# A change to a kernel

A Trainium2 kernel in Tile. Each change is traced through the code before it is run; then its result is given, and at the end why.

## The inputs

From the reference program:

~~~python
D_MODEL = 1024
BATCH = 1
SEQ = 256
DEPTH = 2
CONV_CH = D_MODEL // 2
CONV_WIDTH = 31
DIFF_QK_DIM = 64
DIFF_V_DIM = 2 * DIFF_QK_DIM
DIFF_HEADS = D_MODEL // 256
MOBA_HEAD_DIM = 64
MOBA_HEADS = D_MODEL // 128
MOBA_BLOCK = 256
MOBA_TOPK = 3
MOBA_Q_CHUNK = 32
ATTN_Q_BLOCK = 128
D_FF = 4 * D_MODEL
ROPE_THETA = 10000.0
N_BRANCHES = 3
LN_EPS = 1e-5
NEG = -1e30
DEEPNORM_ALPHA = (2.0 * DEPTH) ** 0.25
DEEPNORM_BETA = (8.0 * DEPTH) ** -0.25
COLS_CONV = 2 * CONV_CH
COLS_DIFF_QK = 2 * DIFF_HEADS * DIFF_QK_DIM
COLS_DIFF_V = DIFF_HEADS * DIFF_V_DIM
COLS_MOBA = MOBA_HEADS * MOBA_HEAD_DIM
COLS_GATE = N_BRANCHES * D_MODEL
IN_COLS = COLS_CONV + 2 * COLS_DIFF_QK + COLS_DIFF_V + 3 * COLS_MOBA + COLS_GATE
DEPTH_2 = 1
N_HEADS = 8
HEAD_DIM = 64
ATTN_WIDTH = N_HEADS * HEAD_DIM
KV_RANK = 128
IDX_HEADS = 8
IDX_DIM = 64
TOPK_MAX = 256
Q_BLOCK = 128
CHUNK = 128
GMLP_GROUPS = 4
GMLP_GROUP_DIM = 128
GMLP_WIDTH = GMLP_GROUPS * GMLP_GROUP_DIM
NUM_BUCKETS = 32
def setup_inputs(seed=0):
    out = dict(first_inputs(seed))
    for name, value in second_inputs(seed + 1).items():
        if name != "x":
            out[name + "_2"] = value
    return out
def setup_inputs(seed=0):
    import zlib
    import numpy as np
    out = dict(_drawn_inputs(seed))
    spreads = {}
    factors = {'b_gate': 5.037,
     'conv_b': 4.14,
     'conv_ln_g': 10.295,
     'conv_ln_b': 4.185,
     'lam_q1': 5.681,
     'lam_k1': 2.8,
     'lam_q2': 3.899,
     'lam_k2': 5.542,
     'diff_subln_g': 4.717,
     'b_ff1': 3.237,
     'kv_norm_g_2': 64.0,
     'ln_v_g_2': 162.52,
     'ln_v_b_2': 63.808,
     'b_spatial_2': 143.972,
     'norm1_g_2': 3.248,
     'norm2_g_2': 16.386,
     'router_group_b_2': 20.917,
     'router_expert_b_2': 50.815,
     'final_norm_g_2': 200.0,
     'rel_bias_2': 5.256}
    for name, (base, spread) in spreads.items():
        noise = np.random.default_rng([zlib.crc32(name.encode()), seed]).standard_normal(out[name].shape)
        drawn = base * np.exp(spread * noise) if base else spread * noise
        out[name] = __import__('jax').numpy.asarray(drawn.astype(out[name].dtype))
    for name, factor in factors.items():
        out[name] = (out[name] * factor).astype(out[name].dtype)
    return out
~~~

## The kernel

This version passes the check below. Parts that the changes do not touch are left out, as marked.

~~~python
import math
from contextlib import ExitStack
import numpy as np
import concourse.bass as bass
import concourse.tile as tile
from concourse import mybir
from concourse._compat import with_exitstack
F32 = mybir.dt.float32
F32R = mybir.dt.float32r
BF16 = mybir.dt.bfloat16
I32 = mybir.dt.int32
U32 = mybir.dt.uint32
AF = mybir.ActivationFunctionType
OP = mybir.AluOpType
AX = mybir.AxisListType.X
PSUM = bass.MemoryType.PSUM
T = 256
D = 1024
DEPTH = 2
NEG = -1e30
ALPHA = (2.0 * DEPTH) ** 0.25
CAP = 64
NE = 32
def _tm(w):
    k, n = w.shape
    kk = 2048 // n
    return [w[i * kk * 128:(i + 1) * kk * 128].reshape(kk, 128, n).transpose(1, 0, 2).reshape(128, 2048)
            for i in range(k // (128 * kk))]
def _fm(w):
    k, n = w.shape
    nk = k // 128
# ... lines 32 to 100 left out
def _colpack(p, second):
    parts, off = [], 0
    def put(name, a):
        nonlocal off
        full = np.zeros((128, a.shape[1]), np.float32)
# ... lines 106 to 157 left out
def _constpack():
    parts, off = [], 0
    def put(name, a):
        nonlocal off
        full = np.zeros((128, a.shape[1]), np.float32)
        full[:a.shape[0]] = a
        parts.append(full)
# ... lines 165 to 182 left out
def _pack(inputs):
# ... lines 184 to 186 left out
    return {
# ... lines 188 to 194 left out
        "xt": x.reshape(2, 128, D).transpose(1, 0, 2).reshape(128, 2048),
# ... lines 196 to 198 left out
def net_kernel(ctx: ExitStack, tc: tile.TileContext, ws, wgu, wdn, cols, cols2, rows, cons, xt, xf, out, dbg=None):
    nc = tc.nc
    V, S, G, PE, SP = nc.vector, nc.scalar, nc.gpsimd, nc.tensor, nc.sync
    dbg = dbg or (lambda name, ap: None)
    cp = ctx.enter_context(tc.tile_pool(name="cp", bufs=1))
    wrp = ctx.enter_context(tc.tile_pool(name="wrp", bufs=3))
    sp = ctx.enter_context(tc.tile_pool(name="sp", bufs=2))
    wsp = ctx.enter_context(tc.tile_pool(name="wsp", bufs=6))
    up = ctx.enter_context(tc.tile_pool(name="up", bufs=16))
    pp = ctx.enter_context(tc.tile_pool(name="pp", bufs=2, space=PSUM))
    def U(name, dt=F32):
        return up.tile([128, 1024], dt, tag="u", name=name)
    def B(name, tag, dt=F32):
        return pp.tile([128, 512], dt, tag="tm" if tag == "tm" else "w", name=name, bufs=4)
    def sm(name, n, dt=F32, bufs=None):
        size, nb = next(c for c in ((96, 16), (384, 8), (512, 6)) if n <= c[0])
        t = sp.tile([128, size], dt, tag=f"s{size}", name=name, bufs=nb)
        return t[:, :n]
# ... lines 217 to 228 left out
    G.memset(wt, 0.0)
    oneb = cp.tile([128, 128], BF16, name="oneb")
    V.memset(oneb, 1.0)
    def warm(n):
        ps = B("warm", "w")
        for _ in range(n):
            PE.matmul(ps[:, 0:128], oneb, oneb, start=True, stop=True)
    warm(48)
# ... lines 237 to 247 left out
    ident = con("id", 128)
# ... lines 249 to 253 left out
    def row(name, tile_ap=None):
        o, n = _ROWS[name]
        t = U("row") if tile_ap is None else tile_ap
        SP.dma_start(t[:, :n], bass.AP(tensor=rows.tensor, offset=rows.offset + o, ap=[[0, 128], [1, n]]))
        return t[:, :n]
    def rstd(var, eps, n, scale=None):
        a = sm("rs_a", 16)
        if scale is None:
            V.tensor_scalar(a[:, :n], var, eps, None, op0=OP.add)
        else:
            V.tensor_scalar(a[:, :n], var, scale, eps, op0=OP.mult, op1=OP.add)
        r = sm("rs_r", 16, bufs=4)
        G.tensor_tensor(r[:, :n], a[:, :n], expo[:, :n], op=OP.pow)
        return r[:, :n]
    def rstd_rows(ss, eps):
        r = sm("rs_r", 16)
        G.tensor_tensor(r[:, 1:2], ss, epsd[:, 0:1] if eps == 1e-5 else epsd[:, 1:2], op=OP.add)
        G.tensor_tensor(r[:, 0:1], r[:, 1:2], expo[:, 0:1], op=OP.pow)
        return r[:, 0:1]
    def row32(name):
        r = row(name)
        S.activation(r, r, AF.Copy, scale=32.0)
# ... lines 276 to 278 left out
    ND = len(sources)
    qmap = [(u, r) for u in range(ND) for r in range(sources[u][1])]
    raws, quarts, last_low = {}, {}, []
    LA = 2
    NU0, NU1 = 5, 4
    def load(u):
        if u < ND and u not in raws:
            n = sources[u][1]
            t = wrp.tile([128, 4096], F32, tag="raw", name="raw")
# ... lines 288 to 290 left out
                for r in range(n):
                    if u == 0 and r % 2 == 0:
                        SP.dma_start(X0[r // 2], xf[:, r * 512:(r + 2) * 512])
                    SP.dma_start(t[:, r * 1024:(r + 1) * 1024], sources[u][0][:, r * 1024:(r + 1) * 1024])
            if u == 1:
                SP.dma_start(ct, cons[:, :192])
                SP.dma_start(ct2, cons[:, 192:CW])
                SP.dma_start(pt, cols)
            raws[u] = t
# ... lines 300 to 307 stand in the diff
        raw = raws[u][:, r * 1024:(r + 1) * 1024]
# ... lines 309 to 328 stand in the diff
        xsrc += [wdn[p][:, r * 1024:(r + 1) * 1024] for r in range(4)]
    ring = ["u"] * NU0 + ["b"] * NB + ["r"] * 12 + ["wh", "wl"] * 6 + ["u"] * NU1
    xq = []
    def ahead_x(n):
        while len(xq) < min(n, len(xsrc)):
            i = len(xq)
            j = i % len(ring)
            if ring[j] == "r":
                j -= NU0 + NB
                if j % 4 == 0:
                    state["raw"] = wrp.tile([128, 4096], F32, tag="raw", name="rawx")
                t = state["raw"][:, (j % 4) * 1024:(j % 4 + 1) * 1024]
# ... lines 341 to 347 left out
            xq.append(t)
    def split2(h, l, src, scale=None):
        if scale is None:
            S.activation(h, src, AF.Copy)
            V.tensor_tensor(l, src, h.bitcast(F32), op=OP.subtract)
        else:
            S.activation(h, src, AF.Copy, scale=scale)
            V.scalar_tensor_tensor(l, src, scale, h.bitcast(F32), op0=OP.mult, op1=OP.subtract)
    class FM:
        def __init__(self, n, name):
            self.H = [U(name + "h", F32R) for _ in range(n)]
            self.L = [U(name + "l", F32R) for _ in range(n)]
        def h(self, k):
            return self.H[k // 4][:, (k % 4) * 256:(k % 4 + 1) * 256]
        def l(self, k):
            return self.L[k // 4][:, (k % 4) * 256:(k % 4 + 1) * 256]
    def mm3(o, lh, ll, rh, rl, first, last):
        PE.matmul(o, lh, rh, start=first, stop=False)
        PE.matmul(o, lh, rl, start=False, stop=False)
        PE.matmul(o, ll, rh, start=False, stop=last)
    def dense_fm(x, nt, nk, done, side=None):
        per = 1024 // (nk * 128)
        bank = None
        for q in range(nt // per):
            wh, wl = quarter()
            for j in range(per):
                n = q * per + j
                if n % 2 == 0:
                    bank = B("fm", "fm")
                o = bank[:, (n % 2) * 256:(n % 2 + 1) * 256]
                for k in range(nk):
                    c = (j * nk + k) * 128
                    mm3(o, wh[:, c:c + 128], wl[:, c:c + 128], x.h(k), x.l(k), k == 0, k == nk - 1)
                if n % 2 == 1 or n == nt - 1:
# ... lines 382 to 409 stand in the diff
                if side and k in (3, 5):
                    side()
            done(banks[0], 0)
# ... lines 413 to 437 stand in the diff
                q2.append(quarter())
                for t in range(2):
# ... lines 440 to 447 stand in the diff
            if k < nk - hold:
                for t in range(2):
                    tm_tile(x, banks[t], t, k0 + k, w[0], w[1], first and k == 0, False)
            else:
                qs.append((k, w))
                tm_tile(x, banks[0], 0, k0 + k, w[0], w[1], first and k == 0, k == nk - 1)
        if done:
            done(0)
# ... lines 456 to 496 stand in the diff
        q = [qr[64 * j:64 * j + 64, c] for j in range(2)]
        k = [kr[64 * j:64 * j + 64, c] for j in range(2)]
        mask = mneg3 if sel is None else sel
        for t, kc, masked in ((0, slice(0, 128), True), (1, slice(0, 256), True)) if sel is not None else (
                (0, slice(0, 128), True), (1, slice(0, 128), False), (1, slice(128, 256), True)):
            o = slice(t * 128 + kc.start, t * 128 + kc.stop)
            for j in range(2):
                PE.matmul(ps[j][:, o], q[j][:, t * 128:(t + 1) * 128], k[j][:, kc], start=True, stop=not masked)
            for j in range(2):
# ... lines 506 to 508 left out
    def softmax(src, sums):
        nm = sm("nm", 2, bufs=4)
        V.tensor_reduce(nm[:, 0:1], src[:, 0:128], AX, OP.max, negate=True)
        V.tensor_reduce(nm[:, 1:2], src[:, 128:384], AX, OP.max, negate=True)
        p = sm("pexp", 384, bufs=4)
        S.activation(p[:, 0:128], src[:, 0:128], AF.Exp, bias=nm[:, 0:1], accum_out=sums[:, 0:1])
        S.activation(p[:, 128:384], src[:, 128:384], AF.Exp, bias=nm[:, 1:2], accum_out=sums[:, 1:2])
        return p
    def probs_t(a):
        ps = B("pt", "at")
        PE.transpose(ps[:, 0:128], a[:, 0:128], ident)
        PE.transpose(ps[:, 128:256], a[:, 128:256], ident)
        PE.transpose(ps[:, 256:384], a[:, 256:384], ident)
        at = sm("aT", 384)
        S.activation(at, ps[:, 0:384], AF.Copy)
        return at
    def pv_fm(o, at, v, i):
        v = [[v[:, t * 512 + (2 * i + j) * 64:t * 512 + (2 * i + j + 1) * 64] for t in range(2)] for j in range(2)]
        for oc, t, ac in ((slice(0, 128), 0, slice(0, 128)), (slice(128, 256), 0, slice(128, 256)),
                          (slice(128, 256), 1, slice(256, 384))):
            for j in range(2):
                PE.matmul(o[64 * j:64 * j + 64, oc], v[j][t], at[j][:, ac],
                          start=t == 0, stop=oc.start == 0 or t == 1)
    cosn, sinn = con("cos", 256), con("sin", 256)
    def rope_done(dst, scale):
        rr = {}
        def f(bank, i):
# ... lines 536 to 546 left out
            G.tensor_tensor(r[:, 0:256], t1[:, 0:256], t2[:, 256:512], op=OP.subtract)
            G.tensor_tensor(r[:, 256:512], t1[:, 256:512], t2[:, 0:256], op=OP.add)
# ... lines 549 to 558 left out
    def step(jobs):
        if jobs:
            try:
                next(jobs[0])
            except StopIteration:
                jobs.pop(0)
    def pump_attn(n=1):
        for _ in range(n):
            step(attn_jobs)
    def pump(n=1):
        for _ in range(n):
# ... lines 570 to 572 left out
    RATES = dict(dq=(0, 2), dk=(3, 0), mq=(0, 4), mk=(2, 2), g1=(2, 4), yb=(2, 4), g2=(2, 4),
                 yc=(0, 4), g0=(2, 4), qi=(4, 0), q=(5, 0), u=(5, 0), gb=(4, 0), pb=(4, 0), ga=(4, 0))
    due = [0, 0]
    def pace(name):
        def f():
            for i, jobs in enumerate((side_jobs, attn_jobs)):
# ... lines 579 to 583 left out
    def two(*jobs):
        jobs = list(jobs)
        while jobs:
            for j in list(jobs):
                try:
                    next(j)
                except StopIteration:
                    jobs.remove(j)
                yield
# ... lines 593 to 599 left out
    tabd = tc.dram_tile([8, 128, 256], F32, name="tabd")
    def prepare():
        V.tensor_copy(identb, ident)
# ... lines 603 to 606 left out
        G.memset(expo, -0.5)
        G.memset(epsd[:, 0:1], 1e-5 * D)
        G.memset(epsd[:, 1:2], 1e-6 * D)
# ... lines 610 to 614 left out
        for l in range(DEPTH):
            lr = sm("lamr", 256)
            row(f"lam{l}", lr)
# ... lines 618 to 625 left out
            V.tensor_tensor(lam[:, l:l + 1], le[:, 0:1], le[:, 1:2], op=OP.subtract)
            V.tensor_scalar(sgc[:, l:l + 1], col(f"sg{l}"), 1.0 - li, None, op0=OP.mult)
        G.memset(hpad[:, :, 0:30], 0.0)
    arena, used = cp.tile([128, 704], F32, name="arena"), [0]
    vec = arena[:, 0:384]
    def biases():
        buck = sm("buck", 384)
        SP.dma_start(buck, cons[:, CW:])
        psb = B("vec", "at")
        PE.matmul(psb[0:8, 0:384], col("rel", 0, 8)[0:32], buck[0:32], start=True, stop=True)
        V.tensor_copy(vec[0:8], psb[0:8, 0:384])
    def bands():
        for part, m0 in enumerate((255, 127)):
            o = vec[0:8, 0:384]
            src = bass.AP(tensor=o.tensor, offset=o.offset + m0, ap=[o.ap[0], [-1, 128], [1, 128]])
            SP.dma_start(tabd[:, :, part * 128:(part + 1) * 128], src)
    R = [None, None]
    X = FM(2, "x")
# ... lines 644 to 646 left out
        V.tensor_tensor(X.L[h], X0[h], X.H[h].bitcast(F32), op=OP.subtract)
        split(2 * h)
        split(2 * h + 1)
    late = None
    for l in range(DEPTH):
# ... lines 652 to 658 left out
        dense_v(x, take_v(vd), late=late, n2=512, done2=take_v(vm))
# ... lines 660 to 666 left out
        def diff_job(part, l=l, dq=dq, dk=dk, vd=vd, yb=yb, obd=obd):
            for h in range(part, 4, 2):
                ps = scores(dq, dk, h)
                yield
                sums = sm("dsum", 4)
# ... lines 672 to 682 left out
                at = probs_t(a)
                yield
                if h % 2 == 0:
                    obd[h // 2] = B("dpv", "at")
# ... lines 687 to 690 left out
                PE.matmul(o[:, 0:128], at[:, 0:128], v0, start=True, stop=True)
                PE.matmul(o[:, 128:256], at[:, 128:256], v0, start=True, stop=False)
                PE.matmul(o[:, 128:256], at[:, 256:384], v1, start=False, stop=True)
                yield
                if h % 2 == 0:
                    continue
                c2 = slice((h // 2) * 512, (h // 2 + 1) * 512)
                osb, on, ss = sm("osb", 512), sm("on", 512), sm("oss", 4)
                S.activation(osb, ob, AF.Copy)
                for a in range(4):
                    c = slice(a * 128, (a + 1) * 128)
                    S.activation(on[:, c], osb[:, c], AF.Square, accum_out=ss[:, a:a + 1])
                r = rstd(ss, 1e-5, 4, scale=1.0 / 128)
                yield
                for a in range(4):
                    c = slice(a * 128, (a + 1) * 128)
                    S.activation(on[:, c], osb[:, c], AF.Copy, scale=r[:, a:a + 1])
                yield
                ps = B("ot", "at")
                for a in range(4):
                    PE.transpose(ps[:, a * 128:(a + 1) * 128], on[:, a * 128:(a + 1) * 128], ident)
                split2(yb.H[0][:, c2], yb.L[0][:, c2], ps, scale=sgc[:, l:l + 1])
                yield
        asb = U("asb")
        def take_a(bank, i):
            S.activation(asb[:, i * 512:(i + 1) * 512], bank, AF.Copy, scale=0.5)
# ... lines 717 to 724 left out
        def conv_job(l=l, ya=ya):
            acc = U("cacc")
            for c in range(4):
                o = acc[:, c * 256:(c + 1) * 256]
                V.tensor_scalar(o, hpad[:, c, 0:256], col(f"cw{l}", c * 31), col(f"cb{l}", c), op0=OP.mult, op1=OP.add)
                for j in range(1, 31):
                    V.scalar_tensor_tensor(o, hpad[:, c, j:j + 256], col(f"cw{l}", c * 31 + j), o,
                                           op0=OP.mult, op1=OP.add)
                    if j % 4 == 0:
                        yield
            cn = U("cn")
            for t in range(2):
                ps = B("ct", "at")
                for c in range(4):
                    PE.transpose(ps[:, c * 128:(c + 1) * 128],
                                 acc[:, c * 256 + t * 128:c * 256 + (t + 1) * 128], ident)
# ... lines 741 to 745 left out
                V.tensor_scalar(cn[:, t * 512:(t + 1) * 512], ps, mv[:, 0:1], r, op0=OP.subtract, op1=OP.mult)
                yield
            for hp in range(2):
                ps = B("cb", "at")
                for c2 in range(2):
                    for t in range(2):
                        c = hp * 2 + c2
                        PE.transpose(ps[:, c2 * 256 + t * 128:c2 * 256 + (t + 1) * 128],
                                     cn[:, t * 512 + c * 128:t * 512 + (c + 1) * 128], ident)
                th = sm("cth", 512)
                z = sm("cz", 512)
                for c2 in range(2):
                    c = hp * 2 + c2
                    s = slice(c2 * 256, (c2 + 1) * 256)
# ... lines 760 to 763 left out
                s = slice(hp * 512, (hp + 1) * 512)
                split2(ya.H[0][:, s], ya.L[0][:, s], z)
                yield
        side_jobs.append(conv_job())
        dense_fm(x, 4, 8, rope_done(dq, 0.125), pace("dq"))
        dense_fm(x, 4, 8, rope_done(dk, 1.0), pace("dk"))
        attn_jobs.append(two(diff_job(0), diff_job(1)))
# ... lines 771 to 774 left out
        def moba_job(part, mq=mq, mk=mk, vm=vm, yc=yc, obm=obm):
            for i in range(part, 4, 2):
                ps = scores(mq, mk, i)
                yield
                p = []
                for j in range(2):
                    sums, rc = sm("msum", 2), sm("mrec", 2)
                    p.append(softmax(ps[j], sums))
                    V.reciprocal(rc, sums)
                    for t, c in ((0, slice(0, 128)), (1, slice(128, 384))):
                        S.activation(p[j][:, c], p[j][:, c], AF.Copy, scale=rc[:, t:t + 1])
                    yield
                at = []
                for j in range(2):
                    at.append(probs_t(p[j]))
                    yield
                if i % 2 == 0:
                    obm[i // 2] = B("mpv", "at")
                ob = obm[i // 2]
                pv_fm(ob[:, (i % 2) * 256:(i % 2 + 1) * 256], at, vm, i)
                if i % 2 == 1:
                    s = slice((i // 2) * 512, (i // 2 + 1) * 512)
                    split2(yc.H[0][:, s], yc.L[0][:, s], ob)
                yield
        attn_jobs.append(two(moba_job(0), moba_job(1)))
        m = [U("m"), U("m")]
        M = None
        for bi, (br, y) in enumerate(((1, yb), (2, yc), (0, ya))):
            gt = [U("gt"), U("gt")]
            def take_gate(bank, i, gt=gt, br=br):
                for a in range(2):
                    n = 2 * i + a
                    S.activation(gt[n // 4][:, (n % 4) * 256:(n % 4 + 1) * 256], bank[:, a * 256:(a + 1) * 256],
                                 AF.Tanh, scale=0.5, bias=bgh[:, l * 24 + br * 8 + n:l * 24 + br * 8 + n + 1])
            dense_fm(x, 8, 8, take_gate, pace(("g1", "g2", "g0")[bi]))
# ... lines 810 to 812 left out
            else:
                drain()
                M = FM(2, "M")
            def take_y(bank, i, gt=gt, bi=bi):
# ... lines 817 to 823 left out
                if bi == 2:
                    s = slice((i % 2) * 512, (i % 2 + 1) * 512)
                    split2(M.H[i // 2][:, s], M.L[i // 2][:, s], d, scale=0.5)
            dense_fm(y, 8, 4, take_y, pace(("yb", "yc", "yc")[bi]))
        banks = [[B("acc", "tm") for _ in range(2)] for _ in range(2)]
        if l == 0:
            R = [U("r"), U("r")]
            for t in range(2):
                SP.dma_start(R[t], xt[:, t * 1024:(t + 1) * 1024])
# ... lines 833 to 853 stand in the diff
        for i in range(9):
            if i < 8:
                nh = FM(1, "hid")
                def take_h(bank, j, nh=nh, i=i):
                    r = sm("hr", 512)
                    for a in range(2):
                        n = i * 4 + 2 * j + a
                        S.activation(r[:, a * 256:(a + 1) * 256], bank[:, a * 256:(a + 1) * 256], AF.Relu,
                                     bias=col(f"bf1{l}", n))
                    V.tensor_tensor(r, r, r, op=OP.mult)
                    s = slice(j * 512, (j + 1) * 512)
                    split2(nh.H[0][:, s], nh.L[0][:, s], r)
                if i == 0:
                    pre = U("pre")
                    def take_pre(bank, t, pre=pre):
                        S.activation(pre[:, t * 512:(t + 1) * 512], bank, AF.Copy)
                    dense_v(X, take_pre, tags="w", late=late)
                    for j in range(2):
                        bank = B("pt", "w")
                        for a in range(2):
                            for t in range(2):
                                c = t * 512 + (2 * j + a) * 128
                                PE.transpose(bank[:, a * 256 + t * 128:a * 256 + (t + 1) * 128], pre[:, c:c + 128], ident)
                        take_h(bank, j)
                else:
                    dense_fm(X, 4, 8, take_h)
# ... lines 880 to 883 left out
            if i and i < 8:
                dense_rows(hid, banks, 0, 4, i == 1)
            if i < 8:
                hid = nh
        last = l == DEPTH - 1
        if last:
            par2.extend([U("p2a"), U("p2b")])
            SP.dma_start(par2[0], cols2[:, 0:1024])
            SP.dma_start(par2[1][:, :cols2.shape[1] - 1024], cols2[:, 1024:])
# ... lines 893 to 912 stand in the diff
    band = [U("band") for _ in range(2)]
    bandv = [b.rearrange("p (h c) -> p h c", c=128) for b in band]
    for part in range(2):
        S.dma_start(bandv[part], tabd[:, :, part * 128:(part + 1) * 128].rearrange("h p c -> p h c"))
    bandv.append(bandv[0])
    def gelu2(dst, src, n):
        a = sm("ge1", 512)[:, :n]
        b = sm("ge2", 512)[:, :n]
        S.activation(b, src, AF.Copy)
        S.activation(a, src, AF.Square)
        V.tensor_scalar(a, a, 0.044715, 1.0, op0=OP.mult, op1=OP.add)
        V.tensor_tensor(a, a, b, op=OP.mult)
        S.activation(a, a, AF.Tanh, scale=math.sqrt(2.0 / math.pi))
        V.scalar_tensor_tensor(dst, a, 1.0, b, op0=OP.add, op1=OP.mult)
    lvg, lvb, bsr = row("lvg"), row("lvb"), row("bs")
    vn = U("vn")
    def take_gv(bank, t):
        S.activation(vn[:, t * 512:(t + 1) * 512], bank, AF.Copy)
    def norm_v(t):
        v = sm("gv", 512)
        gelu2(v, vn[:, t * 512:(t + 1) * 512], 512)
        st = sm("cst", 6)
        V.bn_stats(st, v)
        mv = sm("cmv", 2)
        V.bn_aggr(mv, st)
        r = rstd(mv[:, 1:2], 1e-6, 1, scale=0.25)
        rh = sm("rh", 1)
        V.tensor_scalar(rh, r, 0.5, None, op0=OP.mult)
        V.tensor_scalar(v, v, mv[:, 0:1], rh, op0=OP.subtract, op1=OP.mult)
        G.tensor_tensor(v, v, lvg, op=OP.mult)
        G.tensor_tensor(vn[:, t * 512:(t + 1) * 512], v, lvb, op=OP.add)
    ckt = U("ckt")
    cks, kit, kif, cTT = (ckt[:, i * 256:(i + 1) * 256] for i in range(4))
    witm = cp.tile([128, 16], F32, name="witm")
    Kh, v2 = U("Kh"), U("v2")
    ckss = sm("ckss", 2)
    def take_ck(bank, t):
        c = slice(t * 128, (t + 1) * 128)
        S.activation(cks[:, c], bank[:, 0:128], AF.Copy)
        S.activation(sm("cksq", 128), bank[:, 0:128], AF.Square, accum_out=ckss[:, t:t + 1])
        V.tensor_copy(kit[:, c].rearrange("p (a d) -> p a d", a=2),
                      bank[:, 128:192][:, None, :].to_broadcast([128, 2, 64]))
        V.tensor_scalar(witm[:, t * 8:(t + 1) * 8], bank[:, 192:200], (8 ** -0.5) * (64 ** -0.5), None, op0=OP.mult)
    dense_v(x, take_gv, late=late, n2=256, done2=take_ck)
    def ckv_job():
        r = rstd(ckss, 1e-6, 2, scale=1.0 / 128)
        for t in range(2):
            c = slice(t * 128, (t + 1) * 128)
            S.activation(cks[:, c], cks[:, c], AF.Copy, scale=r[:, t:t + 1])
        yield
        yield
        ps = B("ck", "at")
        for t in range(2):
            c = slice(t * 128, (t + 1) * 128)
            PE.transpose(ps[:, t * 128:(t + 1) * 128], cks[:, c], ident)
            PE.transpose(ps[:, 256 + t * 128:256 + (t + 1) * 128], kit[:, c], ident)
        S.activation(cTT, ps[:, 0:256], AF.Copy, scale=col("kvg"))
        S.activation(kif, ps[:, 256:512], AF.Copy)
        yield
        yield
        for hp in range(2):
            ps = B("kh", "at")
            for a in range(2):
                PE.matmul(ps[:, a * 256:(a + 1) * 256], col("wuk", (hp * 2 + a) * 128, 128), cTT, start=True, stop=True)
            S.activation(Kh[:, hp * 512:(hp + 1) * 512], ps, AF.Copy)
            yield
        for t in range(2):
            ps = B("v2", "at")
            PE.matmul(ps, cTT[:, t * 128:(t + 1) * 128], col("wuv", 0, 512), start=True, stop=True)
            S.activation(v2[:, t * 512:(t + 1) * 512], ps, AF.Copy)
            yield
        G.tensor_tensor(wsm[:, 0:512].rearrange("p (g i) -> p g i", g=4),
                        col("wsp", 0, 512).rearrange("p (g i) -> p g i", g=4),
                        con("tril", 128)[:, None, :].to_broadcast([128, 4, 128]), op=OP.mult)
        for t in range(2):
            norm_v(t)
            yield
    side_jobs.append(ckv_job())
    qif, qf = U("qif"), U("qf")
    selm = Y(192).bitcast(BF16)
    def take_to(dst, scale=1.0):
        def f(bank, i):
            S.activation(dst[:, i * 512:(i + 1) * 512], bank, AF.Copy, scale=scale)
        return f
    dense_fm(x, 4, 8, take_to(qif), pace("qi"))
    def index_job():
        acc = U("iacc")[:, :384]
        for i in range(4):
            ps = [B("ix", "tm"), B("ix", "tm")]
# ... lines 1002 to 1007 left out
            for j in range(2):
# ... lines 1009 to 1011 left out
                for t, cc in ((0, slice(0, 128)), (1, slice(128, 384))):
# ... lines 1013 to 1017 left out
                yield
        V.tensor_tensor(acc[:, 0:128], acc[:, 0:128], con("mneg", 128), op=OP.add)
        V.tensor_tensor(acc[:, 256:384], acc[:, 256:384], con("mneg", 128), op=OP.add)
        for r in range(8):
            for cc in (slice(0, 128), slice(128, 384)):
# ... lines 1023 to 1025 left out
            yield
        V.tensor_scalar(acc, acc, -2e38, NEG, op0=OP.is_gt, op1=OP.mult)
        V.tensor_tensor(selm, acc, mneg3, op=OP.add)
        yield
    side_jobs.append(index_job())
# ... lines 1031 to 1036 left out
    def gmlp_job():
        for gp in range(2):
            ps = B("sp", "at")
            for a in range(2):
                g = gp * 2 + a
                for t in range(2):
                    PE.matmul(ps[:, a * 256 + t * 128:a * 256 + (t + 1) * 128],
                              vn[:, t * 512 + g * 128:t * 512 + (g + 1) * 128], wsm[:, g * 128:(g + 1) * 128],
                              start=True, stop=True)
            v = sm("gv", 512)
            V.tensor_tensor(v.rearrange("p (g t i) -> p g t i", g=2, t=2), ps.rearrange("p (g t i) -> p g t i", g=2, t=2),
                            bsr[:, gp * 256:(gp + 1) * 256].rearrange("p (g i) -> p g i", g=2)[:, :, None, :]
                            .to_broadcast([128, 2, 2, 128]), op=OP.add)
            s = slice(gp * 512, (gp + 1) * 512)
            V.tensor_tensor(v, v, uf[:, s], op=OP.mult)
            split2(yb2.H[0][:, s], yb2.L[0][:, s], v, scale=0.5)
            yield
    ob2 = {}
    def attn2_job(part0):
        for i in range(part0, 4, 2):
            ps = scores(qf, Kh, i, selm)
            s = [sm("s2", 384), sm("s2", 384)]
            for j in range(2):
                for part in range(3):
                    cc = slice(part * 128, (part + 1) * 128)
                    V.tensor_tensor(s[j][:, cc], ps[j][:, cc], bandv[part][:, 2 * i + j, :], op=OP.add)
            yield
            p = []
            for j in range(2):
                sums, rc = sm("msum", 2), sm("mrec", 2)
                p.append(softmax(s[j], sums))
                V.reciprocal(rc, sums)
                for t, cc in ((0, slice(0, 128)), (1, slice(128, 384))):
                    S.activation(p[j][:, cc], p[j][:, cc], AF.Copy, scale=rc[:, t:t + 1])
                yield
            at = []
            for j in range(2):
                at.append(probs_t(p[j]))
                yield
            if i % 2 == 0:
                ob2[i // 2] = B("mpv", "at")
            ob = ob2[i // 2]
            pv_fm(ob[:, (i % 2) * 256:(i % 2 + 1) * 256], at, v2, i)
            if i % 2 == 1:
                sl = slice((i // 2) * 512, (i // 2 + 1) * 512)
                split2(ya2.H[0][:, sl], ya2.L[0][:, sl], ob)
            yield
    side_jobs.insert(0, gmlp_job())
    side_jobs.append(two(attn2_job(0), attn2_job(1)))
    m = [U("m"), U("m")]
    for bi, y in enumerate((yb2, ya2)):
# ... lines 1088 to 1091 left out
        if bi == 1:
            drain()
            M = FM(2, "M")
            ahead_x(NU0 + NB)
        def take_y2(bank, i, gt=gt, bi=bi):
# ... lines 1097 to 1100 left out
            else:
                V.scalar_tensor_tensor(g, g, 1.0, bank, op0=OP.add, op1=OP.mult)
                V.tensor_tensor(d, d, g, op=OP.add)
                s = slice((i % 2) * 512, (i % 2 + 1) * 512)
                split2(M.H[i // 2][:, s], M.L[i // 2][:, s], d, scale=0.5)
        dense_fm(y, 8, 4, take_y2, pace("pb") if bi == 0 else None)
    banks = [[B("acc", "tm") for _ in range(2)] for _ in range(2)]
    n2r = row32("n2g")
    hF = [U("hF"), U("hF")]
    hm = [[sm("hm", 512) for _ in range(2)] for _ in range(2)]
    yb4 = [[None, None], [None, None]]
    psl, psn = B("lg", "at"), B("pos", "at")
    rbr = row("rb", sm("rbr", 40))
# ... lines 1114 to 1128 left out
    def route(t):
# ... lines 1130 to 1138 left out
        o2 = tiny("o2", 32)
        V.tensor_scalar(o2, con("iota", 32), ex[:, 1:2], None, op0=OP.is_equal)
        V.scalar_tensor_tensor(selb[:, t], con("iota", 32), ex[:, 0:1], o2, op0=OP.is_equal, op1=OP.add)
        PE.matmul(psn[:, t * 32:(t + 1) * 32], trib, selb[:, t], start=True, stop=t == 0)
        if t:
            PE.matmul(psn[:, 32:64], oneb, selb[:, 0], start=False, stop=True)
            PE.matmul(psn[:, 64:96], oneb, selb[:, 0], start=True, stop=False)
            PE.matmul(psn[:, 64:96], oneb, selb[:, 1], start=False, stop=True)
        V.scalar_tensor_tensor(posm[:, t], psn[:, t * 32:(t + 1) * 32], 1.0, selb[:, t], op0=OP.add, op1=OP.mult)
        parts[t] = (lg, gm, me, em)
    def rms2(t):
# ... lines 1150 to 1156 stand in the diff
            c = slice(h * 512, (h + 1) * 512)
            V.scalar_tensor_tensor(hm[t][h], r2[:, c], rs, n2r[:, c], op0=OP.mult, op1=OP.mult)
# ... lines 1159 to 1165 stand in the diff
                      start=k == 0, stop=k == 7)
        route(t)
        one_hot(sr0, 0, t)
    def one_hot(sr, g, t):
        V.tensor_tensor(sr[:, t * 256:(t + 1) * 256].rearrange("p (e s) -> p e s", e=4),
                        con("iota", 64)[:, None, :].to_broadcast([128, 4, 64]),
                        posm[:, t, g * 4:(g + 1) * 4][:, :, None].to_broadcast([128, 4, 64]), op=OP.is_equal)
    sr0 = sm("sr", 512, F32R)
    dense_rows(M, banks, 0, 8, True, rms2)
    cov = cp.tile([128, 64], F32, name="cov").rearrange("p (t c) -> p t c", t=2)
    cmi = cp.tile([128, 1], I32, name="cmi")
    cparts = cp.tile([128, 2, 3, 32], BF16, name="cparts")
    def weights():
        for t in range(2):
            lg, gm, me, em = parts[t]
            nm, gs, e, ge = tiny("nm", 2), tiny("gs", 2), tiny("e", 32), tiny("ge", 4)
            V.tensor_scalar(nm[:, 0:1], gm[:, 0:1], -1.0, None, op0=OP.mult)
            V.tensor_scalar(nm[:, 1:2], em[:, 0:1], -1.0, None, op0=OP.mult)
            S.activation(ge, lg[:, 0:4], AF.Exp, bias=nm[:, 0:1], accum_out=gs[:, 0:1])
            S.activation(e, me, AF.Exp, bias=nm[:, 1:2])
            V.scalar_tensor_tensor(e, e, 1.0, selb[:, t], op0=OP.mult, op1=OP.mult, accum_out=gs[:, 1:2])
# ... lines 1187 to 1190 left out
        V.scalar_tensor_tensor(cov, pos, float(CAP), comb, op0=OP.is_ge, op1=OP.mult)
        V.tensor_reduce(nm[:, 0:1], psn[:, 64:96], AX, OP.max)
        V.tensor_copy(cmi, nm[:, 0:1])
        ch = two_tiles("ch")
        V.tensor_scalar(ch, comb, 0.5, None, op0=OP.mult)
        for i in range(3):
            V.tensor_copy(cparts[:, :, i, :], ch)
            if i < 2:
                V.tensor_tensor(ch, ch, cparts[:, :, i, :], op=OP.subtract)
    hH = [U("hH", F32R), U("hH", F32R)]
    hL = [U("hL", F32R), U("hL", F32R)]
    for t in range(2):
        for h in range(2):
            s = slice(h * 512, (h + 1) * 512)
            split2(hH[t][:, s], hL[t][:, s], hm[t][h])
    def gather(g):
# ... lines 1207 to 1214 left out
        G.tensor_copy(sb, sr.bitcast(F32))
        xg = XG
        for k2 in range(4):
            ps = B("ga", "at")
            for kk in range(2):
                c = slice((k2 * 2 + kk) * 128, (k2 * 2 + kk + 1) * 128)
                o = ps[:, kk * 256:(kk + 1) * 256]
# ... lines 1222 to 1227 left out
            else:
                S.activation(dst, ps, AF.Copy)
            yield
        pc = B("cs", "at")
# ... lines 1232 to 1240 left out
        pst = B("pst", "at", BF16)
# ... lines 1242 to 1246 left out
        S.activation(st, pst, AF.Copy)
# ... lines 1248 to 1251 left out
    def gate_up(p):
        xg, cs, st = G_[p // 2]
        p2 = p % 2
        ps = B("gu", "fm")
# ... lines 1256 to 1270 left out
    def turn(p):
        th = HF[p]
        ps = B("ht", "at")
        for c in range(2):
            PE.transpose(ps[:, c * 128:(c + 1) * 128], th[:, c * 128:(c + 1) * 128], ident)
        hf = sm("hf", 256)
        S.activation(hf, ps[:, 0:256], AF.Copy)
        HF[p] = hf
    def down(p):
        hf, st = HF.pop(p), G_[p // 2][2]
        o2 = []
        for half in range(2):
            ps = B("dn", "fm")
# ... lines 1284 to 1289 left out
            split2(oh, ol, ps)
            o2.append((oh, ol))
        for half in range(2):
            for t in range(2):
                lh = st[:, (p % 2) * 256 + t * 128:(p % 2) * 256 + (t + 1) * 128]
                for i in range(2):
                    PE.matmul(yb4[t][half], lh, o2[half][i], start=False, stop=i == 1 and p == NP - 1)
    side_jobs.append(gather(0))
# ... lines 1298 to 1300 left out
    for p in range(NP):
        if p % 2 == 1 and p + 1 < NP:
            side_jobs.append(gather(p // 2 + 1))
# ... lines 1304 to 1311 left out
    with tc.If(rv >= CAP + 1):
# ... lines 1313 to 1317 left out
        hF = [U("hF"), U("hF")]
# ... lines 1319 to 1330 left out
            wd = wrp.tile([128, 4096], F32, tag="raw", name="wdo")
            SP.dma_start(wd, wdn[bass.ds(i, 1)].rearrange("o p c -> p (o c)"))
            for a in range(2):
                w = wrp.tile([128, 4096], F32, tag="raw", name="wgo")
# ... lines 1335 to 1359 left out
    for t in range(2):
        ss = sm("fss", 3)
# ... lines 1362 to 1370 left out
def kernel(**inputs):
# ... lines 1372 to 1376 left out
    for name, a in packed.items():
        a = np.ascontiguousarray(a)
        arrays[f"in_{name}"] = a
        args.append(nc.dram_tensor(f"in_{name}", a.shape, mybir.dt.from_np(a.dtype), kind="ExternalInput").ap())
    args.append(nc.dram_tensor("out_0", (1, T, D), F32, kind="ExternalOutput").ap())
# ... lines 1382 to 1385 left out
~~~

## The check

Each version is built for the chip and then run in the instruction-level simulator with its race detector on. The run must end, and the outputs must be finite and agree with the reference within bounds. A version can fail by a data race, a semaphore race, a deadlock, NaN or inf, wrong values, a read of memory that it has not written, or a refusal by the build. The simulator fills memory that was never written with NaN and refuses most reads of bytes that still belong to an earlier tile. Tile gives a tile its slot at its first write; tiles of one tag take their slots in the order in which the code first writes them, while other ready work may be reordered; a deadlock over slots is found when the kernel is built.

## Change 1, to the kernel above

~~~diff
--- before.py
+++ after.py
@@ -300,8 +300,8 @@
     def ahead(u):
         for i in range(u + 1):
             load(i)
-    def split(q):
-        if q in quarts or q >= len(qmap):
+    def split_h(q):
+        if q in quarts or q < state["q"] or q >= len(qmap):
             return
         u, r = qmap[q]
         ahead(u)
@@ -309,20 +309,28 @@
         wh = wsp.tile([128, 1024], F32R, tag="wh", name="wh")
         wl = wsp.tile([128, 1024], F32R, tag="wl", name="wl")
         S.activation(wh, raw, AF.Copy)
+        quarts[q] = [wh, wl, raw]
+    def split_l(q):
+        if q not in quarts or quarts[q][2] is None:
+            return
+        wh, wl, raw = quarts[q]
+        quarts[q][2] = None
         i = V.tensor_tensor(wl, raw, wh.bitcast(F32), op=OP.subtract)
         if q == 3:
             last_low.append(i)
-        quarts[q] = (wh, wl)
+    def split(q):
+        split_h(q)
+        split_l(q)
     state = {"q": 0}
-    def quarter():
+    def quarter(la=LA):
         q = state["q"]
-        state["q"] += 1
         ahead(qmap[q][0] + 2)
         if qmap[q][0] + 2 >= ND:
             ahead_x(NU0 + NB + 4 * (qmap[q][0] + 3 - ND))
-        for i in range(LA + 1):
+        for i in range(la + 1):
             split(q + i)
-        return quarts.pop(q)
+        state["q"] += 1
+        return quarts.pop(q)[:2]
     xsrc = []
     for p in range(NE // 2):
         xsrc += [wgu[2 * p + a][:, r * 1024:(r + 1) * 1024] for r in range(4) for a in range(2)]
@@ -382,28 +390,35 @@
                     done(bank, n // 2)
             if side:
                 side()
-    def tm_tile(x, banks, t, k, wh, wl, first, last):
+    def tm_tile(x, banks, t, k, wh, wl, first, last, j0=0):
         s = slice(t * 128, (t + 1) * 128)
-        for j, b in enumerate(banks):
+        for j, b in enumerate(banks, j0):
             c = slice(j * 512, (j + 1) * 512)
             PE.matmul(b, x.h(k)[:, s], wh[:, c], start=first, stop=False)
             PE.matmul(b, x.h(k)[:, s], wl[:, c], start=False, stop=False)
             PE.matmul(b, x.l(k)[:, s], wh[:, c], start=False, stop=last)
     def dense_v(x, done, side=None, tags="tm", late=None, n2=0, done2=None):
         banks = [B("tm", tags), B("tm", tags)]
-        qs = [quarter() for _ in range(4)]
-        def go(t, ks, which, first, last, o=None, qs=qs, per=2):
+        def go(t, ks, which, first, last, o=None, q2=None, per=2):
             s = slice(t * 128, (t + 1) * 128)
             n = 1024 // per
             for i, k in enumerate(ks):
                 c = slice((k % per) * n, (k % per + 1) * n)
                 for j, (xl, wl) in enumerate(which):
-                    PE.matmul(banks[t] if o is None else o, (x.l(k) if xl else x.h(k))[:, s], qs[k // per][wl][:, c],
+                    PE.matmul(banks[t] if o is None else o, (x.l(k) if xl else x.h(k))[:, s],
+                              (qs if q2 is None else q2)[k // per][wl][:, c],
                               start=first and i + j == 0,
                               stop=last and i == len(ks) - 1 and j == len(which) - 1)
         lo, hi = range(4), range(4, 8)
         every = [(0, 0), (0, 1), (1, 0)]
+        per = 1024 // n2 if n2 else 0
+        def second():
+            o2 = [B("tm2", tags)[:, :n2] for _ in range(2)]
+            q2 = [quarter()]
+            go(0, range(per), every, True, False, o2[0], q2, per)
+            return o2, q2
         if late is None:
+            qs = [quarter() for _ in range(4)]
             for k in range(8):
                 for t in range(2):
                     go(t, [k], every, k == 0, k == 7)
@@ -413,25 +428,43 @@
             done(banks[1], 1)
             if side:
                 side()
+            if n2:
+                o2, q2 = second()
         else:
+            g0, g1, long, region = late
+            q0 = state["q"]
+            ahead(qmap[q0][0] + 2)
+            for i in range(4):
+                split_h(q0 + i)
+            next(g1), next(g1)
+            if long:
+                next(g1)
+            next(g0), next(g0)
+            if not long:
+                next(g1)
+            next(g0, None)
+            qs = [quarts[q0 + i] for i in range(4)]
             go(0, range(8), [(0, 0)], True, False)
             go(0, range(8), [(1, 0)], False, False)
-        if n2:
-            per = 1024 // n2
-            o2 = [B("tm2", tags)[:, :n2] for _ in range(2)]
-            q2 = [quarter()]
-            go(0, range(per), every, True, False, o2[0], q2, per)
-        if late is not None:
-            late()
+            next(g1), next(g1)
+            for i in range(4):
+                split_l(q0 + i)
+                quarts.pop(q0 + i)
+            state["q"] += 4
+            if long:
+                o2, q2 = second()
+            next(g1), next(g1)
             go(0, range(8), [(0, 1)], False, True)
+            done(banks[0], 0)
+            next(g1, None)
             go(1, lo, [(0, 0), (0, 1)], True, False)
-            done(banks[0], 0)
             go(1, lo, [(1, 0)], False, False)
             go(1, hi, [(0, 0), (0, 1)], False, False)
             go(1, hi, [(1, 0)], False, True)
             done(banks[1], 1)
-            if side:
-                side()
+            region.__exit__(None, None, None)
+            if n2 and not long:
+                o2, q2 = second()
         if n2:
             go(1, range(per), every, True, False, o2[1], q2, per)
             for q in range(1, 8 // per):
@@ -440,8 +473,8 @@
                     go(t, range(q * per, (q + 1) * per), every, False, q == 8 // per - 1, o2[t], q2, per)
             for t in range(2):
                 done2(o2[t], t)
-    def dense_rows(x, banks, k0, nk, first, done=None):
-        hold = 4 if done else 0
+    def dense_rows(x, banks, k0, nk, first, done=None, gen=None, long=False):
+        hold = 4 if done or gen else 0
         qs = []
         for k in range(nk):
             w = quarter()
@@ -456,41 +489,65 @@
             for k, w in qs:
                 tm_tile(x, banks[1], 1, k0 + k, w[0], w[1], first and k == 0, k == nk - 1)
             return done(1)
-    def norm_rows(z, eps, sums, g, b):
-        ss = sm("nss", 1)
-        dump = U("dump")
-        y = U("xn")
+        if gen:
+            region = tc.manual_schedule()
+            region.__enter__()
+            g0, g1 = gen(0), gen(1)
+            for _ in range(5):
+                next(g0)
+            for j, b in enumerate(banks[1]):
+                for k, w in qs:
+                    tm_tile(x, [b], 1, k0 + k, w[0], w[1], first and k == 0, k == nk - 1, j)
+            return g0, g1, long, region
+    def norm_steps(t, R, banks, X, g, b, keep, n1r=None):
         halves = (slice(0, 512), slice(512, 1024))
-        if sums is None:
-            S.activation(dump, z, AF.Square, accum_out=ss)
-            r = rstd_rows(ss, eps)
+        z, zs, y = U("z"), sm("zs", 2), U("xn")
+        for h in range(2):
+            V.scalar_tensor_tensor(z[:, halves[h]], R[t][:, halves[h]], ALPHA, banks[t][h], op0=OP.mult, op1=OP.add,
+                                   accum_out=zs[:, h:h + 1])
+            yield
+        nm, ss = sm("nnm", 1), sm("nss", 2)
+        V.tensor_scalar(nm, zs[:, 0:1], zs[:, 1:2], -1.0 / D, op0=OP.add, op1=OP.mult)
+        S.activation(sm("dump", 512).bitcast(BF16), z, AF.Square, bias=nm, accum_out=ss[:, 0:1])
+        V.scalar_tensor_tensor(y, z, nm, g, op0=OP.add, op1=OP.mult)
+        r = rstd_rows(ss[:, 0:1], 1e-5)
+        yield
+        for c in halves:
+            V.scalar_tensor_tensor(y[:, c], y[:, c], r, b[:, c], op0=OP.mult, op1=OP.add)
+        yield
+        xn = y
+        if n1r is not None:
+            S.activation(sm("dump", 512).bitcast(BF16), y, AF.Square, accum_out=ss[:, 1:2])
+            r = rstd_rows(ss[:, 1:2], 1e-6)
+        yield
+        if n1r is not None:
+            xn = U("xn")
             for c in halves:
-                V.scalar_tensor_tensor(y[:, c], z[:, c], r, g[:, c], op0=OP.mult, op1=OP.mult)
-        else:
-            nm = sm("nnm", 1)
-            V.tensor_scalar(nm, sums[:, 0:1], sums[:, 1:2], -1.0 / D, op0=OP.add, op1=OP.mult)
-            S.activation(dump, z, AF.Square, bias=nm, accum_out=ss)
-            V.scalar_tensor_tensor(y, z, nm, g, op0=OP.add, op1=OP.mult)
-            r = rstd_rows(ss, eps)
-            for c in halves:
-                V.scalar_tensor_tensor(y[:, c], y[:, c], r, b[:, c], op0=OP.mult, op1=OP.add)
-        return y
-    def to_fm(xn, t, x, full=None):
+                V.scalar_tensor_tensor(xn[:, c], y[:, c], r, n1r[:, c], op0=OP.mult, op1=OP.mult)
+        yield
+        at = lambda a: a.rearrange("p (k t) -> p k t", k=4)[:, :, t * 128:(t + 1) * 128]
+        p3 = []
         for h in range(2):
             ps = B("tr", "at")
             for kk in range(4):
-                k = 4 * h + kk
-                src = xn[:, k * 128:(k + 1) * 128] if full is None else xn[h][:, kk * 128:(kk + 1) * 128]
-                PE.transpose(ps[:, kk * 128:(kk + 1) * 128], src, ident)
+                PE.transpose(ps[:, kk * 128:(kk + 1) * 128], xn[:, (4 * h + kk) * 128:(4 * h + kk + 1) * 128], ident)
+            p3.append(ps.rearrange("p (k t) -> p k t", k=4))
+            S.activation(at(X.H[h]), p3[h], AF.Copy)
+        yield
+        for h in range(2):
+            V.tensor_tensor(at(X.L[h]), p3[h], at(X.H[h]).bitcast(F32), op=OP.subtract)
+        keep(t, y)
+    def to_fm(xn, t, full):
+        for h in range(2):
+            ps = B("tr", "at")
+            for kk in range(4):
+                PE.transpose(ps[:, kk * 128:(kk + 1) * 128], xn[h][:, kk * 128:(kk + 1) * 128], ident)
             p3 = ps.rearrange("p (k t) -> p k t", k=4)
             at = lambda a: a.rearrange("p (k t) -> p k t", k=4)[:, :, t * 128:(t + 1) * 128]
-            if full is not None:
-                if h:
-                    V.tensor_copy(at(full[h]), p3)
-                else:
-                    S.activation(at(full[h]), p3, AF.Copy)
+            if h:
+                V.tensor_copy(at(full[h]), p3)
             else:
-                split2(at(x.H[h]), at(x.L[h]), p3)
+                S.activation(at(full[h]), p3, AF.Copy)
     def scores(qr, kr, i, sel=None):
         ps = [B("sc", "tm"), B("sc", "tm")]
         c = slice(i * 256, (i + 1) * 256)
@@ -833,21 +890,10 @@
         X = FM(2, "x")
         g1, b1, bf = row32(f"l1g{l}"), row(f"l1b{l}"), row(f"bf2{l}")
         V.tensor_scalar(bf, bf, 1.0 / ALPHA, None, op0=OP.mult)
-        def ln1(t, banks=banks, X=X, R=R, g1=g1, b1=b1, bf=bf):
-            z, zs = U("z"), sm("zs", 2)
-            for h in range(2):
-                c = slice(h * 512, (h + 1) * 512)
-                V.scalar_tensor_tensor(z[:, c], R[t][:, c], ALPHA, banks[t][h],
-                                       op0=OP.mult, op1=OP.add, accum_out=zs[:, h:h + 1])
-            xn = norm_rows(z, 1e-5, zs, g1, b1)
-            def rest():
-                to_fm(xn, t, X)
-                R[t] = U("r")
-                G.tensor_tensor(R[t], xn, bf, op=OP.add)
-            if t:
-                return rest
-            rest()
-        late = dense_rows(M, banks, 0, 8, True, ln1)
+        def keep1(t, y, R=R, bf=bf):
+            R[t] = U("r")
+            G.tensor_tensor(R[t], y, bf, op=OP.add)
+        late = dense_rows(M, banks, 0, 8, True, gen=lambda t: norm_steps(t, R, banks, X, g1, b1, keep1))
         dbg(f"r1_{l}", R)
         banks = [[B("acc", "tm") for _ in range(2)] for _ in range(2)]
         hid = None
@@ -893,20 +939,10 @@
         X = FM(2, "x")
         g2, b2 = row32(f"l2g{l}"), row(f"l2b{l}")
         n1r = row32("n1g") if last else None
-        def ln2(t, banks=banks, X=X, R=R, g2=g2, b2=b2, n1r=n1r):
-            z, zs = U("z"), sm("zs", 2)
-            for h in range(2):
-                c = slice(h * 512, (h + 1) * 512)
-                V.scalar_tensor_tensor(z[:, c], R[t][:, c], ALPHA, banks[t][h], op0=OP.mult, op1=OP.add,
-                                       accum_out=zs[:, h:h + 1])
-            R[t] = norm_rows(z, 1e-5, zs, g2, b2)
-            xn = R[t] if n1r is None else norm_rows(R[t], 1e-6, None, n1r, None)
-            if t:
-                return lambda: to_fm(xn, t, X)
-            if n1r is not None:
-                warm(24)
-            to_fm(xn, t, X)
-        late = dense_rows(hid, banks, 0, 4, False, ln2)
+        def keep2(t, y, R=R):
+            R[t] = y
+        late = dense_rows(hid, banks, 0, 4, False, gen=lambda t: norm_steps(t, R, banks, X, g2, b2, keep2, n1r),
+                          long=last)
         dbg(f"r2_{l}", R)
     x = X
     wsm = U("wsm")
@@ -1150,7 +1186,7 @@
         r2 = U("r")
         for h in range(2):
             V.tensor_tensor(r2[:, h * 512:(h + 1) * 512], banks[t][h], R[t][:, h * 512:(h + 1) * 512], op=OP.add)
-        ss, dump = sm("nss", 1), U("dump")
+        ss, dump = sm("nss", 1), sm("dump", 512).bitcast(BF16)
         S.activation(dump, r2, AF.Square, accum_out=ss)
         rs = rstd_rows(ss, 1e-6)
         for h in range(2):
@@ -1159,7 +1195,7 @@
         for h in range(2):
             yb4[t][h] = B("yacc", "tm")
             PE.matmul(yb4[t][h], ident, r2[:, h * 512:(h + 1) * 512], start=True, stop=False)
-        to_fm(hm[t], t, None, full=hF)
+        to_fm(hm[t], t, hF)
         for k in range(8):
             PE.matmul(psl[:, t * 40:(t + 1) * 40],
                       hF[k // 4][:, (k % 4) * 256 + t * 128:(k % 4) * 256 + (t + 1) * 128], col("rw", k * 40, 40),
~~~

### Trace

1. The diff, hunk by hunk.
 - `split` becomes `split_h` (the S copy into `wh`) and `split_l` (the V subtraction into `wl`). `quarts[q]` is now a list `[wh, wl, raw]`. Tags "wh" and "wl" are in pool `wsp`, with `bufs=6`.
 - `quarter(la=LA)` gains a look-ahead parameter, and `state["q"]` advances after the splits.
 - `tm_tile` gets `j0`. `dense_v` gets a `late` path driven by two generators, plus `second()` and the close of a `region`.
 - `dense_rows` gets `gen`, opens `tc.manual_schedule()`, and finishes row tile 1 bank by bank.
 - `norm_rows` becomes `norm_steps`, with its dump moved from tag "u" to "s512" as BF16. `to_fm` keeps only the full form.
 - ln1 and ln2 use `norm_steps`; the last ln2 passes `long=last`. `warm(24)` goes. `rms2` also takes its dump from "s512".

2. Do the split names and indices still match their readers? `split_h(q)` returns when `q < state["q"]`, so a popped quarter is never split again. `quarter` returns `quarts.pop(q)[:2]`, which is the pair its callers unpack. The late path builds `qs` from the full lists and indexes only 0 and 1. `split_l` clears entry 2, so each `wl` is written once. Closed by `if q not in quarts or quarts[q][2] is None`.

3. Do the generators step correctly? `norm_steps` yields after each z half (1, 2), the mean and square (3), the bias (4), the second square (5), `xn` (6), and the transposes with the H copies (7); the eighth `next` ends it. g0 gets 5 in `dense_rows`, then 2, then `next(g0, None)`. In the long case g1 gets 2+1, then 2, then 2, then the last. Otherwise it gets 2, 1, 2, 2 and the last. Both total 8 and no bare `next` meets the end.

4. Is X read before it is written? `go(0, ...)` reads columns of row tile 0. g0 writes H at step 7 and L at step 8, and both precede the first `go(0, ...)`. `go(1, ...)` follows `next(g1, None)`. The low weights are read by `go(0, range(8), [(0, 1)], ...)`, after all four `split_l`. Closed.

5. Arithmetic. `(z + nm) * g`, then `* r + b`, with r = (ss + eps·D)^-0.5 and g from `row32`, is the removed formula. For the RMS part, `ss[:, 1:2]` is written before `rstd_rows` reads it. The dump is 512 F32 words viewed as 1024 BF16 in SBUF, it is never read, and `accum_out` stays F32. Each V subtraction has one PSUM input, `p3[h]`, and one SBUF input, which the Trainium skill allows.

6. PSUM slots, long case. The "tm" tag has 4 banks, held by the accumulators. g0 has read `banks[0]` of the accumulators in `dense_rows`, and g1's first two steps read the other two. First writes come as `banks[0]`, `o2[0]`, `banks[1]`, `o2[1]`: four writes for four released banks. In the case `tags="w"` the order is two "tr", `banks[0]`, two "tr", `banks[1]`; the first "tr" pair is read by g0's last step before g1's pair is written. Closed.

7. The "u" slots in the last region. Live near the peak: two `par2`, `b2`, `n1r`, y0, y1, two bands, three rows, two H and two L, which is 15 of 16. `xn` of g0 is finished by its transposes before L is written, and g2 is finished by then. On the printed lines this fits.

8. The "s512" slots in the router: `hm` takes 4, `sr0` 1 and the dump 1, so six of six; the dump of t=0 is free before that of t=1. It fits on the printed lines.

9. The "wh"/"wl" slots around `dense_rows` and `dense_v`. In ln2 with `nk` = 4, all four quarters are held and the last `quarter()` has split two ahead, so six of six are taken. The late path then does `split_h(q0 + i)` for i = 0..3. q0 and q0+1 exist; q0+2 and q0+3 need slots from held quarters, whose last readers are the `tm_tile` calls for `banks[1]`, already emitted. No cycle there.

10. The next allocation, in the long case. After the four pops, `state["q"]` = q0+4 and `if long: o2, q2 = second()` runs inside the region. `second` calls `quarter()` with the default, so `la` = 2 and the loop splits q0+4, q0+5 and q0+6. The quarters q0..q0+3 are still live: `go(1, lo, ...)` and `go(1, hi, ...)` read both their halves and come later. The count is 4 + 3 = 7 against `bufs=6`. The new parameter `la` is never given another value by any printed call.

11. Who frees a slot for q0+6? Its `wh` is written by `S.activation(wh, raw, AF.Copy)`, and needs one of the wh tiles of q0..q0+5. The earliest to be free is q0's, after `go(1, lo, [(1, 0)], ...)`. That matmul is behind `next(g1), next(g1)` and `next(g1, None)`, which include `S.activation(at(X.H[h]), p3[h], AF.Copy)` for t=1, on the same S engine and written after the blocked copy. V has the same shape: `wl` of q0+6 waits on q0's low half, read by `go(1, lo, ...)`, which needs g1's `X.L` and step 6 on V.

12. Does q0+6 exist? `dense_v(x, take_gv, late=late, n2=256, ...)` uses 4 quarters, then 1024/256 = 4 k-tiles per quarter, so 2 more; q0+6 is the first quarter of the following `dense_fm(x, 4, 8, take_to(qif), ...)`. It lies within `qmap`.

13. Did the earlier version have the same seven? Yes: it held four `qs` and called `quarter()` before `late()`. There the scheduler could let g1's work overtake the blocked copy, since other ready work may be reordered. Here the code lies between `region.__enter__()` and `region.__exit__(...)` of a manual schedule, which by its name keeps the written order. Its definition is not printed, so this is the remaining uncertainty. With that order kept, S waits for PE, PE waits for X of row tile 1, and that waits for S.

14. The other two late calls: the FFN one has `n2` = 0 and no `second()`; layer 1's first one is not long, so `second()` runs after `region.__exit__` and may be reordered as before. Only the last norm is exposed.

15. Weighing: names, steps, arithmetic, PSUM, "u" and "s512" all close. The one fault is the seventh "wh"/"wl" pair inside the ordered region, a slot cycle that does not depend on timing. The forecast is a deadlock over slots found when the kernel is built.

Verdict before the run: it deadlocks (chance of passing: 14 in 100).

### Result

The version deadlocked.

~~~text
DeadlockException: Deadlock detected!
Tile wh_9258 (needed by I-9260, InstActivation from kernel.py::311) is waiting for a slot of tag 'wh' (without tag= or offset=, a tile's tag is its name) of pool 'wsp' (bufs=6); all of that tag's slots are held by wh_9096, wh_9106, wh_9184, wh_9187, wh_9250, wh_9254.
Tile raw_9523 (needed by I-9524, InstDMACopy from kernel.py::289) is waiting for a slot of tag 'raw' (without tag= or offset=, a tile's tag is its name) of pool 'wrp' (bufs=3); all of that tag's slots are held by raw_9182, raw_9248, raw_9378.
If the tiles on a line above must be live at the same time, raise bufs= for their tag or give some of them another tag.
  line 1418, in kernel: with tile.TileContext(nc) as tc:
~~~

## Trying a fix

Steps 10 and 11 found it: wh_9258 is q0+6's high half; the six holders match q0 to q0+5 against `bufs=6`. The stalled raw_9523 is likely a consequence. Within the region `second()` may look only one quarter ahead, which the unused parameter `la` can express.

~~~diff
--- before.py
+++ after.py
@@ -413,7 +413,7 @@
         every = [(0, 0), (0, 1), (1, 0)]
         per = 1024 // n2 if n2 else 0
-        def second():
+        def second(la=LA):
             o2 = [B("tm2", tags)[:, :n2] for _ in range(2)]
-            q2 = [quarter()]
+            q2 = [quarter(la)]
             go(0, range(per), every, True, False, o2[0], q2, per)
             return o2, q2
@@ -453,5 +453,5 @@
             state["q"] += 4
             if long:
-                o2, q2 = second()
+                o2, q2 = second(1)
             next(g1), next(g1)
             go(0, range(8), [(0, 1)], False, True)
~~~

With `second(1)`, the long case splits q0+4 and q0+5 only: 4 + 2 = 6 pairs for `bufs=6`. The split of q0+6 moves to the `quarter()` after `region.__exit__`, when all readers of q0..q0+3 are already written. The other two `second()` calls keep their default. The risk left is a later slot fault that this deadlock hid, in "u" or "s512", whose counts are close to full. Chance of passing: 78 in 100.

The patched version passed the check.

The patched version passed, though it was not run on a chip. This confirms that six live pairs fit and that the feared "u" or "s512" fault does not arise; whether `second(0)` would be needed is answered too, since one quarter of look-ahead suffices. The patch cures the fault and gives up only the early split of q0+6 inside the region. The region's ordering still rests on an unprinted definition.

## Why change 1 failed

The deciding rule is that a tile of tag 'wh' beyond `bufs=6` waits for a release, and where the written order is kept, that release must not depend on work written later on the waiting engine. It comes from `wsp` and the region opened by `tc.manual_schedule()`. Before change 1 the count also reached seven, but no such region is printed there, so the work in `late()` could likely be taken ahead of the blocked copy.

On a chip. The build stops while the instructions are being ordered, so no program exists and nothing reaches a chip.

The trace in hindsight. The forecast of a deadlock was right, and steps 10 and 11 decided it. One detail of step 11 is false: q0's low half is last read by `go(1, lo, [(0, 0), (0, 1)], ...)`, which reads X.H and not X.L, so on V it is step 6 alone that closes that loop. Recounted: eight steps for each generator, 15 "u" slots from step 7's list, and q0+6 as the first quarter of the `qi` call. Step 13 rested on the name of `tc.manual_schedule()`, whose definition is not printed; the deadlock and the pass of the patched version both fit that reading. Steps 7 and 8 rested on printed lines only, and the first build stopped before it could settle their sums. The patched version built and passed, so the "u" and "s512" slots cause no deadlock.

To carry over. When a change puts a prefetch inside a hand-ordered region, count for each tag the prefetched tiles together with those still to be read, against `bufs`. Where they exceed it, check that the release that the next tile waits for does not depend on an instruction written later on the blocked engine.
